# A change to a kernel

A Trainium2 kernel in raw Bass. Each change is traced through the code before it is run; then its result is given, and at the end why.

## The inputs

From the reference program:

~~~python
D_MODEL = 1024
BATCH = 1
SEQ = 256
DEPTH = 2
N_MIXERS = 4
EPS = 1e-6
MACARON_W = 0.5
D_FF = 2816
ROPE_BASE = 10000.0
REL_BUCKETS = 32
REL_MAX_DIST = 128
MLA_HEADS = 16
MLA_Q_RANK = 384
MLA_KV_RANK = 256
MLA_NOPE = 64
MLA_ROPE = 32
MLA_V = 64
MLA_Q_BLOCK = 128
RWKV_HEAD = 64
RWKV_HEADS = D_MODEL // RWKV_HEAD
RWKV_DECAY_LORA = 64
RWKV_A_LORA = 64
RWKV_GATE_LORA = 160
RWKV_GN_EPS = 64e-5
MOBA_HEADS = 16
MOBA_HEAD_DIM = D_MODEL // MOBA_HEADS
MOBA_BLOCK = 256
MOBA_TOPK = 3
MOBA_Q_CHUNK = 32
RET_HEADS = 4
RET_DK = D_MODEL // RET_HEADS
RET_DV = 2 * D_MODEL // RET_HEADS
RET_CHUNK = 128
RET_GN_EPS = 1e-5
DEPTH_2 = 1
CTX_LEN = 256
GRID_W = 64
MIX_WIDTH = D_MODEL
HY_WIDTH = MIX_WIDTH // 2
HG_WIDTH = MIX_WIDTH - HY_WIDTH
HG_HEADS = 4
HG_HEAD_DIM = HG_WIDTH // HG_HEADS
HY_ORDER = 2
HY_SHORT = 3
HY_BANDS = 16
HY_POS_DIM = 2 * HY_BANDS + 1
HY_FILTER_HIDDEN = 64
HY_DECAY_TARGET = 1e-2
HY_FAST_DECAY = 0.3
HY_SLOW_DECAY = 1.5
HY_WINDOW_SHIFT = 0.05
def setup_inputs(seed=0):
    out = dict(first_inputs(seed))
    for name, value in second_inputs(seed + 1).items():
        if name != "x":
            out[name + "_2"] = value
    return out
def setup_inputs(seed=0):
    import zlib
    import numpy as np
    out = dict(_drawn_inputs(seed))
    spreads = {}
    factors = {'mla_q_norm': 4.717,
     'rwkv_wd1': 4.492,
     'rwkv_wd2': 4.583,
     'rwkv_a0': 3.289,
     'rwkv_gn_b': 6.034,
     'ctx_2': 8.0,
     'c_ctx_2': 8.0,
     'norm1_g_2': 2.968,
     'hy_conv_b_2': 6.742,
     'hy_pos_b1_2': 3.593,
     'hy_freq1_2': 8.0,
     'hy_freq2_2': 8.0,
     'hy_norm_g_2': 4.83,
     'hg_lb_2': 6.098,
     'hg_norm_g_2': 6.924,
     'norm2_g_2': 5.123}
    for name, (base, spread) in spreads.items():
        noise = np.random.default_rng([zlib.crc32(name.encode()), seed]).standard_normal(out[name].shape)
        drawn = base * np.exp(spread * noise) if base else spread * noise
        out[name] = jnp.asarray(drawn.astype(out[name].dtype))
    for name, factor in factors.items():
        out[name] = (out[name] * factor).astype(out[name].dtype)
    return out
~~~

## The kernel

This version passes the check below. Parts that the changes do not touch are left out, as marked.

~~~python
from contextlib import ExitStack
import numpy as np
import concourse.bass as bass
from concourse import mybir
P = 128
D = 1024
KT = D // P
T = 256
TT = T // P
FF = 2816
FG = 256
NG = FF // FG
# ... lines 13 to 19 stand in the diff
NOPE, ROPE = 64, 32
QK = NOPE + ROPE
HD = 64
# ... lines 23 to 27 left out
GRID = 64
NE = 16
CAP = 2 * T // NE
EFF = 2048
# ... lines 32 to 38 stand in the diff
F32 = mybir.dt.float32
BF16 = mybir.dt.bfloat16
# ... lines 41 to 44 left out
def layout(sizes):
    at, out = 0, {}
# ... lines 47 to 58 left out
CON, NCON = layout([
# ... lines 60 to 66 left out
def shape_constants():
    con = np.zeros((P, NCON), np.float32)
# ... lines 69 to 81 left out
    for lev in range(NLEV):
# ... lines 83 to 122 left out
    first, last = np.log(1e-2) / 1.5, np.log(1e-2) / 0.3
# ... lines 124 to 214 left out
def build(nc, a, out):
    with ExitStack() as ctx:
# ... lines 217 to 219 left out
        def sem(name):
            if name not in sems:
                sems[name] = ctx.enter_context(nc.semaphore(name))
            return sems[name]
        ring = sb("ring", NRING * SLOT)
        xT = sb("xT", KT * T)
        hT_sq = sb("hT_sq", 2 * KT * T)
        hT, sq = hT_sq[:, 0:KT * T], hT_sq[:, KT * T:]
        vec = sb("vec", NVEC)
        con = sb("con", NCON)
# ... lines 230 to 232 left out
        coef = sb("coef", 64)
        rstd = sb("rstd", T)
        sil = sb("sil", 2 * T)
        hid = sb("hid", 2 * T)
        small = sb("small", 256)
        zeros = sb("zeros", 512, BF16)
        ARENA = 32368
# ... lines 240 to 244 left out
        ps = ctx.enter_context(nc.psum_tensor("ps", [P, 8, 512], F32))
        def v(name, i=0, n=1):
            o, _ = VEC[name]
            return vec[:, o + i:o + i + n]
# ... lines 249 to 251 left out
        def ar(off, n):
            assert off + n <= ARENA, (off, n)
            return arena[:, off:off + n]
        def tiles(ap, b=T):
            return ap.rearrange("p (a b) -> p a b", b=b)
        x3, h3, sq3 = (tiles(t[:, :]) for t in (xT, hT, sq))
# ... lines 258 to 260 left out
        ident, ones, blk = k("ident"), k("ones"), k("blk")
        def slot(seq):
            s = seq % NRING
            return ring[:, s * SLOT:(s + 1) * SLOT]
        def ada_slot(j):
            return tiles(ar(ADA0 + j * SLOT, SLOT), D)
        def acc(m):
            return ps[:, 2 + m // 2, (m % 2) * T:(m % 2 + 1) * T]
# ... lines 269 to 275 stand in the diff
            return ap.unsqueeze(1).to_broadcast([ap.shape[0], n, ap.shape[1]])
        m_c = tiles(ar(0, 6 * T))
        m_q = tiles(ar(1536, HEADS * T))
        m_k = tiles(ar(5632, HEADS * T))
        m_v = tiles(ar(9728, TT * D), D)
# ... lines 281 to 296 left out
        c_ab, c_ak, c_rb, c_rk, c_vs, c_bt, c_kt, c_y, c_t, c_tt = (
# ... lines 298 to 342 left out
        mix3 = h3
        y_c = tiles(ar(B1 + 8192, 3072))
        y_t = ar(B1 + 11264, 3072).rearrange("p (t c) -> p t c", t=TT)
        y_cc = tiles(ar(B1 + 4096, 1024), HYW)
# ... lines 347 to 379 stand in the diff
        block = ctx.enter_context(nc.Block())
        def slot_done(seq):
            if seq < 3:
                return "mla_in", 6
            if seq < 6:
# ... lines 385 to 406 left out
        def _(sp):
# ... lines 408 to 411 left out
            def tables():
                sp.dma_start(con[:, head:], a["con"][:, head:]).then_inc(sem("tables_landed"), 16)
                sp.dma_start(c_rows[:, D:], a["c_rows"][:, D:]).then_inc(sem("tables_landed"), 16)
            def ada_round(r, wait):
                for j in range(NADA):
                    if wait:
                        sp.wait_ge(sem("ada_used"), 4 * r - 3 + j)
                    sp.dma_start(ada_slot(j).rearrange("p a b -> p (a b)"), a["ada"][4 * r + j, :, :]) \
                        .then_inc(sem(f"ada_landed{j}"), 16)
            def ffn_group(t):
                sp.wait_ge(sem("gate_used"), t + 1)
                sp.dma_start(gate_w[:, :], a["ffn_gate"][t, :, :]).then_inc(sem("gate_landed"), 16)
                sp.wait_ge(sem("gate_up_ready"), 2 * t + 1)
                sp.dma_start(up_w[:, :], a["ffn_up"][t, :, :]).then_inc(sem("up_landed"), 16)
                sp.wait_ge(sem("down_used"), t + 1)
                sp.dma_start(down_w[:, :], a["ffn_down"][t, :, :]).then_inc(sem("down_landed"), 16)
# ... lines 428 to 432 left out
            def load(seq):
                if seq >= NRING:
# ... lines 435 to 442 stand in the diff
                if r == 0:
                    start()
            ffn(0)
            tables()
            for seq in range(SEQ_MLA, SEQ_RWKV):
# ... lines 448 to 452 left out
            sp.wait_ge(sem("rwkv_y"), KT)
            ffn(3, 0, 2)
            sp.wait_ge(sem("x_ready"), 5 * KT)
            for dst, name in ((big, "big"), (f_win, "win"), (f_pos, "pos_w"), (f_bias.rearrange("p a b -> p (a b)"), "hy_bias")):
                sp.dma_start(dst, a[name]).then_inc(sem("filter_landed"), 16)
            ffn(3, 2)
            for seq in range(SEQ_B2, SEQ_B2 + NRING):
# ... lines 460 to 490 stand in the diff
            def landed(seq):
                pe.wait_ge(sem(f"ring_landed{seq % NRING}"), 16 * (seq // NRING + 1))
            def norm(i):
                for kt in range(KT):
                    pe.wait_ge(sem("squares"), 4 * i + kt // 2 + 1)
                    last = mm(norm_sums(i), ones, sq3[:, kt, :], start=kt == 0, stop=kt == KT - 1)
                last.then_inc(sem("norm_sum"), 1)
            def h_part(i, kt):
                pe.wait_ge(sem("h_ready"), KT * (i - 1) + kt + 1)
            def open_banks(b0, signals=()):
                for b in range(4):
                    mm_ = mm(ps[:, b0 + b, :], zeros[:, 0:P], zeros[:, :], start=True, stop=False, skip_group_check=True)
                    if b < len(signals):
                        mm_.then_inc(sem(signals[b]), 1)
# ... lines 505 to 511 left out
                            pe.wait_ge(sem("gate_landed"), 16 * t + 16)
# ... lines 513 to 520 left out
                            pe.wait_ge(sem("up_landed"), 16 * t + 16)
# ... lines 522 to 545 left out
            def k_outer(out_of, seq0, rhs3, done, kts=range(KT), ready=None):
                for kt in kts:
# ... lines 548 to 551 left out
                    for m in range(KT):
                        last = mm(out_of(m), slot(seq0 + kt // 2)[:, (kt % 2) * D + m * P:(kt % 2) * D + (m + 1) * P],
                                  rhs3[:, kt, :], start=(kt == 0 and m % 2 == 0), stop=kt == KT - 1,
                                  skip_group_check=True)
# ... lines 556 to 559 left out
            def mla():
# ... lines 561 to 652 left out
                k_outer(acc, 8, m_o, "proj_slot")
            def heads(bank, lhs, rhs, start=True, stop=True):
                for kt in range(KT):
                    for r in (slice(0, 64), slice(64, 128)):
# ... lines 657 to 670 stand in the diff
                for n, (buf, o) in enumerate(((r_g, 0), (r_b, 64))):
                    pe.wait_ge(sem("rwkv_mix"), n + 1)
# ... lines 673 to 718 left out
                for p, (name, left, right) in enumerate(c_first):
                    for c in range(NCH):
# ... lines 721 to 729 left out
                        heads((4 * p + c) % 8, left[:, :, cut], k("i64") if right is None else right[:, :, cut]) \
                            .then_inc(sem("rw_first"), 1)
                for lev in range(1, 6):
                    n = 4 * (lev - 1)
                    for c in range(NCH):
# ... lines 735 to 748 stand in the diff
                    if c < NCH:
                        o = 2 + c % 2
                        heads(0, c_ak[c], c_vs[c], stop=c == 0)
# ... lines 752 to 763 left out
                        heads(1, c_tt[c], c_y[c]).then_inc(sem("rw_u"), 1)
                        pe.wait_ge(sem("rw_u_s"), c + 1)
                        if c < NCH - 1:
                            heads(4, c_bt[c], c_t[c], start=False).then_inc(sem("rw_ds"), 1)
                        heads(o, c_rb[c], c_t[c], start=False).then_inc(sem("rw_o"), 1)
# ... lines 769 to 802 left out
                    pe.wait_ge(sem("x_ready"), 6 * KT)
# ... lines 804 to 840 left out
            def hgrn():
                pe.wait_ge(sem("hg_gates"), 1)
                pe.wait_ge(sem("b2_evac"), len(B2_UNITS))
                pe.wait_ge(sem("hy_mixed"), 4)
# ... lines 845 to 882 left out
                for h in range(HGH):
                    o, e0 = half(2, h), slice(h * P, (h + 1) * P)
# ... lines 885 to 892 left out
                last.then_inc(sem("hg_out"), 1)
# ... lines 894 to 896 left out
                last.then_inc(sem("hg_out"), 1)
# ... lines 898 to 927 left out
            def hyena_back():
                pe.wait_ge(sem("hy_normed"), 1)
                for m in range(4):
                    for tt in range(TT):
                        last = tr(ps[:, 2 + m, tt * P:(tt + 1) * P], y_m[:, tt, m * P:(m + 1) * P], ident)
                    last.then_inc(sem("hy_back"), 1)
# ... lines 934 to 1011 stand in the diff
                                last = mm(ps[q:q + 32, 3, :], e_hT[:, i, 32 * n:32 * n + 32],
                                          w[:, i * D + nn * 512:i * D + (nn + 1) * 512],
# ... lines 1014 to 1030 stand in the diff
            norm(0)
            ffn(0, 1)
            norm(1)
            mla()
            norm(2)
# ... lines 1036 to 1048 left out
            hgrn()
            b2_out()
# ... lines 1051 to 1062 stand in the diff
            def copy(dst, src):
                return f(dst, src, ACT.Copy)
# ... lines 1065 to 1067 left out
            def root(buf):
                n_root[0] += 1
                act.wait_ge(sem("root_in"), n_root[0])
                f(buf, buf, ACT.Sqrt).then_inc(sem("root_out"), 1)
            n_shift = [0]
            def norm(i, ready, src=x3, dst=h3, shift=None):
                if i >= 1:
                    act.wait_ge(sem("norm_sum"), i)
                for b in range(4):
                    if ready is not None:
                        act.wait_ge(sem("x_ready"), KT * (ready - 1) + 2 * b + 2)
                    f(sq3[:, 2 * b:2 * b + 2, :], src[:, 2 * b:2 * b + 2, :], ACT.Square).then_inc(sem("squares"), 1)
                root(rstd[:, :])
                if shift is not None:
                    for m in range(KT):
                        act.wait_ge(sem("h_scaled"), KT * n_shift[0] + m + 1)
                        f(dst[:, m, :], dst[:, m, :], ACT.Identity, bias=shift[:, m:m + 1]).then_inc(sem("h_ready"), 1)
                    n_shift[0] += 1
            def modulated(i, ready, layer, s):
                at = 72 * layer + 24 * s
# ... lines 1088 to 1095 left out
            def mla():
# ... lines 1097 to 1112 left out
                def exponentials(b):
# ... lines 1114 to 1117 left out
                    for hh in range(4):
                        f(m_p0[b % 2][:, hh, :], ps[:, s, hh * P:(hh + 1) * P], ACT.Exp, bias=st[:, 8 + hh:9 + hh],
                          scale=QK ** -0.5, accum_out=st[:, 16 + hh:17 + hh]).then_inc(sem("mla_exp"), 1)
                        f(m_p1[b % 2][:, hh, :], half(s + 1, hh), ACT.Exp, bias=st[:, 12 + hh:13 + hh],
                          scale=QK ** -0.5, accum_out=st[:, 20 + hh:21 + hh]).then_inc(sem("mla_exp"), 1)
# ... lines 1123 to 1134 left out
            def heads(bank):
                return tiles(ps[:, bank, :], HD)
# ... lines 1137 to 1178 left out
                    act.wait_ge(sem("rw_Y"), n + 1)
# ... lines 1180 to 1226 left out
            def hgrn():
# ... lines 1228 to 1235 left out
                act.wait_ge(sem("hg_out"), 1)
                copy(g_F[:, 0], two(ps[:, 2:4, :])).then_inc(sem("hg_os"), 1)
                act.wait_ge(sem("hg_os"), 1)
                f(sq3[:, 0:4, :], g_F[:, 0], ACT.Square).then_inc(sem("hg_os"), 1)
                root(g_F[:, 1])
            def hyena_step(u):
# ... lines 1242 to 1246 left out
                elif u == HY_TURN:
                    for i in range(6):
                        act.wait_ge(sem("hy_turned"), i + 1)
                        copy(y_t[:, i // 3, (i % 3) * HYW:(i % 3 + 1) * HYW], ps[:, 2 + i, :]).then_inc(sem("hy_rows"), 1)
# ... lines 1251 to 1256 left out
            def hyena_back():
                for m in range(4):
                    act.wait_ge(sem("hy_back"), m + 1)
# ... lines 1260 to 1292 stand in the diff
            modulated(0, None, 0, 0)
            ffn(0)
            modulated(1, 1, 0, 1)
            act.wait_ge(sem("tables_landed"), 32)
            f(c_rows[:, D:], c_rows[:, D:], ACT.Silu).then_inc(sem("c_ready"), 1)
# ... lines 1298 to 1310 left out
            norm(6, 6)
            norm(7, 7, shift=mods[:, 144:152])
            b2_in()
            hyena_back()
            hgrn()
# ... lines 1316 to 1324 stand in the diff
            pool.wait_ge(sem("h_ready"), 5 * KT)
            for c in range(NCH):
                for buf in (c_t[c], c_tt[c]):
                    nc.gpsimd.tensor_copy(buf, bcm(k("i64"), KT)).then_inc(sem("rw_ident"), 1)
        @block.vector
        def _(dve):
            n_order = [0]
            def done(ins):
                n_order[0] += 1
                ins.then_inc(sem("dve_order"), 1)
                dve.wait_ge(sem("dve_order"), n_order[0])
            tt_, ts, stt, cp = (nc.vector.tensor_tensor, nc.vector.tensor_scalar, nc.vector.scalar_tensor_tensor,
# ... lines 1337 to 1348 left out
            def norm(i, src, dst, scale, name="h_scaled"):
                dve.wait_ge(sem("norm_sum"), i + 1)
                inverse_root(ts(rstd[:, :], norm_sums(i), 1.0 / D, EPS, ALU.mult, ALU.add), rstd[:, :])
                for m in range(KT):
                    stt(out=dst[:, m, :], in0=src[:, m, :], scalar=scale[:, m:m + 1], in1=rstd[:, :], op0=ALU.mult, op1=ALU.mult) \
                        .then_inc(sem(name), 1)
            def scale_of(at, g, src=mods, to=0):
                done(stt(out=coef[:, to:to + 8], in0=src[:, at:at + 8], scalar=1.0, in1=g, op0=ALU.add, op1=ALU.mult))
            def gate_of(at, factor):
                done(ts(coef[:, 8:16], mods[:, at:at + 8], factor, None, ALU.mult))
            n_residual = [0]
            def residual(src=None, end=None):
                for m in range(KT):
                    if end and m in (0, 2, 4):
                        dve.wait_ge(sem("out_part"), 3 * n_residual[0] + m // 2 + 1)
                    elif end and m == 6:
                        dve.wait_ge(sem(end[0]), end[1])
                    stt(out=x3[:, m, :], in0=acc(m) if src is None else src(m), scalar=coef[:, 8 + m:9 + m],
                        in1=x3[:, m, :], op0=ALU.mult, op1=ALU.add).then_inc(sem("x_ready"), 1)
                n_residual[0] += 1
# ... lines 1369 to 1474 left out
            def heads(bank):
                return tiles(ps[:, bank, :], HD)
            def rwkv():
                dve.wait_ge(sem("h_ready"), 5 * KT)
# ... lines 1479 to 1550 left out
                        dve.wait_ge(sem("rw_Z"), 4 * (lev - 1) + c + 1)
# ... lines 1552 to 1577 left out
                before = n_order[0]
# ... lines 1579 to 1581 left out
                            op1=ALU.add).then_inc(sem("dve_order"), 1)
                    if m > 0:
                        dve.wait_ge(sem("dve_order"), before + m)
# ... lines 1585 to 1700 left out
                dve.wait_ge(sem("hg_out"), 2)
# ... lines 1702 to 1704 left out
                tt_(mix3[:, 4:8, :], o, g_g, ALU.mult).then_inc(sem("hg_mixed"), 1)
            def hyena():
                rows = T // GRID
# ... lines 1708 to 1731 left out
                        last = tt_((y_m if o else y_z)[:, tt, :], ps[:, 6 + tt, :], y_t[:, tt, HYW * (o + 1):HYW * (o + 2)], ALU.mult)
                    last.then_inc(sem("hy_z"), 1)
# ... lines 1734 to 1748 stand in the diff
                done(red(e_st[:, 2:4], e_aff, AXX, ALU.add))
# ... lines 1750 to 1808 stand in the diff
                at = site(layer, s)
                scale_of(at + 8, v("norm_g", 8 * (3 * layer + s), 8))
                norm(i, x3, h3, coef[:, 0:8])
# ... lines 1812 to 1854 left out
            scale_of(8, v("norm1_g", 0, 8), src=cmods, to=16)
            norm(8, ctx3, hc3, coef[:, 16:24])
            hyena()
            hgrn()
            gate_of(144 + 16, 1.0)
# ... lines 1860 to 1871 stand in the diff
    import concourse.bacc as bacc
# ... lines 1873 to 1883 left out
~~~

## The check

Each version is built for the chip and then run in the instruction-level simulator with its race detector on. The run must end, and the outputs must be finite and agree with the reference within bounds. A version can fail by a data race, a semaphore race, a deadlock, NaN or inf, wrong values, a read of memory that it has not written, or a refusal by the build. The simulator fills memory that was never written with NaN and refuses most reads of bytes that still belong to an earlier tile.

## Change 1, to the kernel above

~~~diff
--- before.py
+++ after.py
@@ -13,7 +13,6 @@
 NFFN = 4
 SLOT = 2048
 NRING = 4
-E_RING = 6
 NADA = 4
 EPS = 1e-6
 HEADS = 16
@@ -32,7 +31,7 @@
 SEQ_MLA = 0
 SEQ_RWKV = 12
 SEQ_B2 = 32
-SEQ_MOE = 52
+SEQ_END = 52
 PER_EXPERT = 12
 ADA_FIRST = 2
 N_MODS = 72 + 72 + 48
@@ -269,7 +268,7 @@
         def half(bank, m):
             return ps[:, bank + m // 2, (m % 2) * T:(m % 2 + 1) * T]
         def norm_sums(i):
-            return ps[:, 0 if i == 10 else 7, 0:T]
+            return ps[:, 7, 0:T]
         def bc(ap, n):
             return ap.unsqueeze(2).to_broadcast([ap.shape[0], ap.shape[1], n])
         def bcm(ap, n):
@@ -347,33 +346,37 @@
         y_ss = tiles(ar(B1 + 5120, 1024), HYW)
         y_z = y_m = tiles(ar(B1 + 16384, 1024), HYW)
         HY_CONV, HY_TURN, HY_FORWARD, HY_INVERSE, HY_NORM = 6, 10, (11, 14), (13, 16), 17
-        e_h = tiles(ar(0, TT * D), D)
-        e_aff = ar(2048, TT * NE).rearrange("p (t e) -> p t e", t=TT)
-        e_rank = ar(2080, TT * NE).rearrange("p (t e) -> p t e", t=TT)
-        e_tie = ar(2112, TT * NE).rearrange("p (t e) -> p t e", t=TT)
-        e_row = ar(2144, T)
-        e_st = ar(2400, 16)
-        e_cmp = tiles(ar(8432, 8 * T))
-        e_early = tiles(ar(2672, TT * T))
-        e_sel = ar(3184, TT * NE * CAP).rearrange("p (t e c) -> p t e c", t=TT, c=CAP)
-        e_rep = ar(4208, P)
-        e_diag = tiles(ar(4336, TT * NE * P), P)
-        e_back = tiles(ar(8432, NE * T))
-        e_x = tiles(ar(12528, KT * NE * CAP), NE * CAP)
-        e_four = [ar(off, TT * NE // 2 * P).rearrange("p (t e r c) -> p t e r c", t=TT, e=NE // 2, c=CAP) for off in (10480, 0)]
-        e_xe = tiles(ar(16624, KT * CAP), CAP)
-        e_s = ar(20976, 512)
-        e_h2 = ar(21488, 512)
-        e_hT = tiles(ar(22000, 512), P)
-        e_y = ar(22512, 512)
-        e_bk = ar(23024, T)
-        E_FIRST, E_SECOND = 4, 10
+        e_sel = ar(8192, TT * NE * CAP).rearrange("p (t e c) -> p t e c", t=TT, c=CAP)
+        e_aff = ar(9216, TT * NE).rearrange("p (t e) -> p t e", t=TT)
+        e_rank = ar(9248, TT * NE).rearrange("p (t e) -> p t e", t=TT)
+        e_tie = ar(9280, TT * NE).rearrange("p (t e) -> p t e", t=TT)
+        e_row = ar(9312, T)
+        e_st = ar(9568, 16)
+        e_early = tiles(ar(9600, TT * T))
+        e_cmp = tiles(con[:, 640:640 + 8 * T])
+        e_s = ar(10112, 512)
+        e_h2 = ar(10624, 512)
+        e_hT = tiles(ar(11136, 512), P)
+        e_y = ar(11648, 512)
+        e_xe = tiles(ar(12160, KT * CAP), CAP)
+        e_bk = ar(12416, T)
+        e_wide = ar(12672, TT * P).rearrange("p (t r c) -> p t r c", t=TT, c=CAP)
+        e_pick = tiles(ar(12928, TT * CAP), CAP)
+        e_h = tiles(ar(17152, TT * D), D)
+        e_gate = ar(31488, 512)
         o_row = e_h
-        def first_tokens(kt):
-            return ps[:, kt // 4, (kt % 4) * E_FIRST * CAP:(kt % 4 + 1) * E_FIRST * CAP]
-        def e_slot(j):
-            return (ring[:, 0:2 * SLOT], ring[:, 2 * SLOT:], ar(16880, 2 * SLOT), ar(ARENA - 4 * SLOT, 2 * SLOT),
-                    ar(ARENA - 2 * SLOT, 2 * SLOT), hT_sq[:, :])[j % E_RING]
+        e_slots = [ar(n, 2 * SLOT) for n in (0, 2 * SLOT, 13056, 19200, 19200 + 2 * SLOT, 19200 + 4 * SLOT)] \
+            + [ring[:, 0:2 * SLOT], ring[:, 2 * SLOT:], hT_sq[:, :]]
+        E_RING = len(e_slots)
+        E_LANDED = [(f"ada_landed{j}", 16 * (N_MODS // 8)) for j in range(NADA)] \
+            + [(name, 16 * NFFN * NG) for name in ("gate_landed", "up_landed")] \
+            + [(f"ring_landed{j}", 4 * SEQ_END) for j in (0, 2, 1)]
+        def spread_room(e):
+            return half(4, e) if e < 8 else half(2, e - 8) if e < 12 else half(4, e - 12)
+        def rows(tt):
+            return ps[:, 4 + 2 * tt:6 + 2 * tt, :]
+        def picked_room(e):
+            return ps[:, 1 if e == 0 else 2, 0:KT * CAP], ps[:, 1 if e == 0 else 2, T:2 * T]
         CTX_AT = 4
         FILTER_AT, FILTER_STEPS = 3, 7
         assert FILTER_AT + FILTER_STEPS == NG - 1
@@ -435,8 +438,10 @@
                     name, n = slot_done(seq - NRING)
                     sp.wait_ge(sem(name), n)
                 sp.dma_start(slot(seq), a["ring_w"][seq, :, :]).then_inc(sem(f"ring_landed{seq % NRING}"), 16)
-            def expert_load(e, j):
-                sp.dma_start(e_slot(j), a["experts"][PER_EXPERT * e + j, :, :]).then_inc(sem(f"pair_landed{j % E_RING}"), 16)
+            def expert_load(n):
+                if n >= E_RING:
+                    sp.wait_ge(sem("moe_slot"), n - E_RING + 1)
+                sp.dma_start(e_slots[n % E_RING], a["experts"][n, :, :]).then_inc(sem(E_LANDED[n % E_RING][0]), 16)
             sp.dma_start(c_rows[:, 0:D], a["c_rows"][:, 0:D]).then_inc(sem("c_landed"), 16)
             for r in range(ADA_FIRST):
                 ada_round(r, r > 0)
@@ -460,31 +465,25 @@
                 load(seq)
             sp.wait_ge(sem("filter_done"), 2)
             sp.dma_start(ctx3.rearrange("p a b -> p (a b)"), a["ctxT"]).then_inc(sem("ctx_landed"), 16)
-            for seq in range(SEQ_B2 + NRING, SEQ_MOE):
+            for seq in range(SEQ_B2 + NRING, SEQ_END):
                 load(seq)
-            sp.wait_ge(sem("hg_mixed"), 1)
-            for j in range(2, E_RING - 1):
-                expert_load(0, j)
-            for j in range(2):
-                sp.wait_ge(sem("proj_slot"), 8 + 2 * j + 2)
-                expert_load(0, j)
-            sp.wait_ge(sem("x_ready"), 8 * KT)
+            sp.wait_ge(sem("hy_mixed"), 4)
             sp.dma_start(e_early.rearrange("p a b -> p (a b)"), a["earlier"]).then_inc(sem("early_landed"), 16)
-            sp.wait_ge(sem("e_turned"), 2)
-            expert_load(0, E_RING - 1)
-            with sp.Fori(0, NE - 1) as e:
-                for j in range(E_RING, PER_EXPERT):
-                    sp.wait_ge(sem("moe_slot"), PER_EXPERT * e + (j - E_RING + 1))
-                    expert_load(e, j)
-                for j in range(E_RING):
-                    sp.wait_ge(sem("moe_slot"), PER_EXPERT * e + (PER_EXPERT - E_RING + j + 1))
-                    expert_load(e + 1, j)
-            for j in range(E_RING, PER_EXPERT):
-                sp.wait_ge(sem("moe_slot"), PER_EXPERT * (NE - 1) + j - E_RING + 1)
-                expert_load(NE - 1, j)
-            sp.wait_ge(sem("row_ready"), 1)
-            sp.dma_start(out.rearrange("(t p) n -> p t n", p=P), o_row).then_inc(sem("out_stored"), 16)
-            sp.wait_ge(sem("out_stored"), 16)
+            for n in range(2):
+                expert_load(n)
+            sp.wait_ge(sem("hg_out"), 1)
+            for n in range(2, 6):
+                expert_load(n)
+            for n in range(6, 8):
+                sp.wait_ge(sem("proj_slot"), 8 + 2 * (n - 6) + 2)
+                expert_load(n)
+            sp.wait_ge(sem("e_turned"), 3)
+            for n in range(8, PER_EXPERT * NE):
+                expert_load(n)
+            for tt in range(TT):
+                sp.wait_ge(sem("row_ready"), tt + 1)
+                sp.dma_start(out[tt * P:(tt + 1) * P, :], o_row[:, tt, :]).then_inc(sem("out_stored"), 16)
+            sp.wait_ge(sem("out_stored"), 16 * TT)
         @block.tensor
         def _(pe):
             mm, tr = nc.tensor.matmul, nc.tensor.transpose
@@ -657,14 +656,6 @@
                         last = mm(ps[r, bank, kt * HD:(kt + 1) * HD], lhs[r, kt, :], rhs[r, :] if len(rhs.shape) == 2 else rhs[r, kt, :],
                                   start=start and (stop or kt == 0), stop=stop, skip_group_check=True)
                 return last
-            def blocks(bank, lhs, rhs, to=None):
-                for kt in range(KT):
-                    for q in range(4) if to is None else (0, 2):
-                        r, i, j, o = (q, q % 2, q % 2, q) if to is None else (q, 1, 0, q + 1) if to == "below" else (q + 1, 0, 1, q)
-                        r, o = slice(32 * r, 32 * r + 32), slice(32 * o, 32 * o + 32)
-                        last = mm(ps[o, bank, kt * HD + 32 * j:kt * HD + 32 * j + 32], lhs[r, kt, 32 * i:32 * i + 32],
-                                  rhs[r, kt, 32 * j:32 * j + 32], start=True, stop=True, skip_group_check=True)
-                return last
             def rwkv():
                 pe.wait_ge(sem("rwkv_mix"), 1)
                 landed(12)
@@ -735,14 +726,14 @@
                         pe.wait_ge(sem("rw_T"), n + c + 1)
                         if lev == 1:
                             pe.wait_ge(sem("rw_first_a"), 9 + c)
-                        blocks(c, c_ab[c], c_t[c], "below" if lev == 5 else None).then_inc(sem("rw_Y"), 1)
+                        heads(c, c_ab[c], c_t[c]).then_inc(sem("rw_Y"), 1)
                     for c in range(NCH):
                         pe.wait_ge(sem("rw_Ys"), n + c + 1)
                         if lev == 1:
                             pe.wait_ge(sem("rw_first_d"), 17 + c)
                         if lev < 5:
-                            blocks(c, c_tt[c], c_y[c])
-                        blocks(4 + c, c_y[c], c_tt[c], "above" if lev == 5 else None).then_inc(sem("rw_Z"), 1)
+                            heads(c, c_tt[c], c_y[c])
+                        heads(4 + c, c_y[c], c_tt[c]).then_inc(sem("rw_Z"), 1)
                 pe.wait_ge(sem("rw_T"), 6 * NCH)
                 for c in range(NCH + 1):
                     cut = slice(c * CH, (c + 1) * CH)
@@ -934,78 +925,89 @@
             def b2_out():
                 pe.wait_ge(sem("hg_mixed"), 1)
                 k_outer(lambda m: half(0, m), 48, mix3, "proj_slot", kts=range(4, KT))
-            def gather(kt, out_, e0, e1):
+            def routing():
+                for kt in range(KT):
+                    h_part(9, kt)
+                    last = mm(ps[0:NE, 4, 0:T], v("rw", kt * NE, NE), h3[:, kt, :], start=kt == 0, stop=kt == KT - 1)
+                last.then_inc(sem("e_turned"), 1)
+                pe.wait_ge(sem("e_rows"), 1)
                 for tt in range(TT):
-                    last = mm(out_, e_h[:, tt, kt * P:(kt + 1) * P],
-                              e_sel[:, tt, e0:e1, :].rearrange("p e c -> p (e c)"), start=tt == 0, stop=tt == 1)
-                last.then_inc(sem("e_gathers"), 1)
-            def routing():
-                for tt in range(TT):
-                    for kt in range(KT):
-                        h_part(9, kt)
-                        last = tr(ps[:, 2 * tt + kt // 4, (kt % 4) * P:(kt % 4 + 1) * P], h3[:, kt, tt * P:(tt + 1) * P], ident)
+                    last = tr(ps[:, 5, tt * NE:(tt + 1) * NE], e_row[0:NE, tt * P:(tt + 1) * P], ident[0:NE, 0:NE])
                 last.then_inc(sem("e_turned"), 1)
                 for tt in range(TT):
                     for kt in range(KT):
-                        last = mm(ps[:, 4, tt * NE:(tt + 1) * NE], h3[:, kt, tt * P:(tt + 1) * P], v("rw", kt * NE, NE),
-                                  start=kt == 0, stop=kt == KT - 1)
+                        last = tr(ps[:, 2 * tt + kt // 4, (kt % 4) * P:(kt % 4 + 1) * P], h3[:, kt, tt * P:(tt + 1) * P], ident)
                 last.then_inc(sem("e_turned"), 1)
                 pe.wait_ge(sem("e_aff"), 2)
                 for tt in range(TT):
-                    last = tr(ps[0:NE, 5, tt * P:(tt + 1) * P], e_aff[:, tt, :], ident)
+                    last = tr(ps[0:NE, 6, tt * P:(tt + 1) * P], e_aff[:, tt, :], ident)
                 last.then_inc(sem("e_aff_t"), 1)
-                pe.wait_ge(sem("e_rows"), 3)
+                pe.wait_ge(sem("e_rows"), 4)
+                spread(range(0, 12))
+            def spread(es):
+                for e in es:
+                    if e >= 12:
+                        pe.wait_ge(sem("e_ranked"), (e | 1) - 11)
+                    mm(spread_room(e), ident[0:NE, e:e + 1].to_broadcast([NE, P]), e_row[0:NE, :], start=True, stop=True) \
+                        .then_inc(sem("e_spread"), 1)
+            def picked(e):
+                pe.wait_ge(sem("moe_pick"), e + 1)
+                x_out, back_out = picked_room(e)
+                for kt in range(KT):
+                    for tt in range(TT):
+                        last = mm(x_out[:, kt * CAP:(kt + 1) * CAP], e_h[:, tt, kt * P:(kt + 1) * P], e_pick[:, tt, :],
+                                  start=tt == 0, stop=tt == 1)
+                for tt in range(TT):
+                    last = tr(back_out[:, tt * P:(tt + 1) * P], e_wide[:, tt, :, :].rearrange("p r c -> p (r c)"), ident)
+                last.then_inc(sem("moe_back"), 1)
+            def along_rows(out_of, name_of):
+                for kt in range(KT):
+                    o = out_of(kt)
+                    last = mm(o, name_of(kt).to_broadcast([P, o.shape[0]]), ident, start=True, stop=True)
+                last.then_inc(sem("row_consts"), 1)
+            def experts():
+                def weights(n):
+                    name, before = E_LANDED[n % E_RING]
+                    pe.wait_ge(sem(name), before + 16 * (n // E_RING + 1))
+                    return e_slots[n % E_RING]
+                picked(0)
+                spread(range(12, NE))
                 for e in range(NE):
-                    if e == E_SECOND:
-                        pe.wait_ge(sem("e_select"), 1)
-                        for kt in range(KT):
-                            gather(kt, first_tokens(kt), 0, E_FIRST)
-                    mm(half(0, e), ident[0:NE, e:e + 1].to_broadcast([NE, P]), e_row[0:NE, :], start=True, stop=True) \
-                        .then_inc(sem("e_spread"), 1)
-            def way_back():
-                pe.wait_ge(sem("e_select"), 3 + 2 * P // CAP)
-                for e in range(NE):
-                    if e % 2 == 0 and e >= 4:
-                        pe.wait_ge(sem("e_back"), e // 2 - 1)
-                    for tt in range(TT):
-                        last = mm(half(2, e % 4)[:, tt * P:(tt + 1) * P],
-                                  e_four[e // (NE // 2)][:, tt, e % (NE // 2), :, :].rearrange("p r c -> p (r c)"),
-                                  e_diag[:, tt * NE + e, :], start=True, stop=True)
-                    if e % 2:
-                        last.then_inc(sem("e_gathers"), 1)
-                pe.wait_ge(sem("e_back"), NE // 2)
-            def experts():
-                def expert(e, first=False):
-                    def weights(j):
-                        pe.wait_ge(sem(f"pair_landed{j % E_RING}"), 16 * (PER_EXPERT // E_RING) * e + 16 * (j // E_RING + 1))
-                        return e_slot(j)
+                    n0 = PER_EXPERT * e
                     pe.wait_ge(sem("moe_x"), e + 1)
                     for part in range(2):
+                        if e == 0 and part == 1:
+                            pe.wait_ge(sem("moe_bk"), 1)
+                        if e == 1 and part == 0:
+                            pe.wait_ge(sem("row_consts_s"), 3)
                         for kt in range(KT):
                             if kt % 2 == 0:
-                                pair = weights(4 * part + kt // 2)
-                            w = pair[:, (kt % 2) * SLOT:(kt % 2 + 1) * SLOT]
+                                w = weights(n0 + 4 * part + kt // 2)
                             for n in range(4):
-                                last = mm(ps[32 * n:32 * n + 32, part, :], e_xe[:, kt, :], w[:, n * 512:(n + 1) * 512],
+                                last = mm(ps[32 * n:32 * n + 32, part, :], e_xe[:, kt, :],
+                                          w[:, (kt % 2) * SLOT + n * 512:(kt % 2) * SLOT + (n + 1) * 512],
                                           start=kt == 0, stop=kt == KT - 1, skip_group_check=True)
                             if kt % 2 == 1:
                                 last.then_inc(sem("moe_slot"), 1)
-                    if first:
-                        pe.wait_ge(sem("e_select"), 3)
-                        for kt in range(KT):
-                            if kt >= 4:
-                                pe.wait_ge(sem("e_gather"), KT + kt - 3)
-                            gather(kt, ps[:, 4 + kt % 4, 0:(NE - E_FIRST) * CAP], E_FIRST, NE)
-                        way_back()
-                        pe.wait_ge(sem("e_gather"), 2 * KT)
-                        open_banks(4)
+                    pe.wait_ge(sem("moe_bk"), e + 1)
                     pe.wait_ge(sem("moe_h"), e + 1)
                     for i in range(4):
                         last = tr(ps[:, 2, i * P:(i + 1) * P], e_h2[:, i * P:(i + 1) * P], ident)
                     last.then_inc(sem("moe_turned"), 1)
+                    if e == 0:
+                        along_rows(lambda kt: ps[64 * (kt // 4):64 * (kt // 4) + 64, 3, (kt % 4) * P:(kt % 4 + 1) * P],
+                                   lambda kt: coef[:, 8 + kt:9 + kt])
+                        along_rows(lambda kt: ps[:, kt // 4, (kt % 4) * P:(kt % 4 + 1) * P], lambda kt: v("final_g2", kt))
+                        for tt in range(TT):
+                            for kt in range(KT):
+                                mm(rows(tt)[:, kt // 4, (kt % 4) * P:(kt % 4 + 1) * P], x3[:, kt, tt * P:(tt + 1) * P], ident,
+                                   start=kt % 4 == 0, stop=True, skip_group_check=True)
+                        pe.wait_ge(sem("row_consts_s"), 1)
                     pe.wait_ge(sem("moe_hT"), e + 1)
                     for n in range(4):
-                        w = weights(8 + n)
+                        if n == 2 and e < NE - 1:
+                            picked(e + 1)
+                        w = weights(n0 + 8 + n)
                         for i in range(4):
                             for nn in range(2):
                                 q = 64 * nn + 32 * (i % 2)
@@ -1014,17 +1016,14 @@
                                           start=n == 0 and i < 2, stop=n == 3 and i >= 2, skip_group_check=True)
                         last.then_inc(sem("moe_slot"), 1)
                     pe.wait_ge(sem("moe_y"), e + 1)
-                    if first:
-                        pe.wait_ge(sem("e_back"), NE // 2 + 1)
-                    for i in range(4):
+                    for tt in range(TT):
                         for nn in range(2):
                             r = slice(64 * nn, 64 * nn + 64)
-                            last = mm(half(4, 4 * nn + i), e_y[r, i * P:(i + 1) * P], e_bk[r, :],
+                            last = mm(rows(tt)[:, nn, :], e_bk[r, tt * P:(tt + 1) * P], e_y[r, :],
                                       start=False, stop=True, skip_group_check=True)
-                    last.then_inc(sem("moe_o"), 1)
-                expert(0, first=True)
-                with pe.Fori(1, NE) as e:
-                    expert(e)
+                        if e == NE - 1:
+                            last.then_inc(sem("rows_ready"), 1)
+                    last.then_inc(sem("moe_o"), 1) if e < NE - 1 else None
             pe.wait_ge(sem("zeros"), 1)
             open_banks(2, ("gate_used", "gate_up_ready", "down_used"))
             pe.wait_ge(sem("start_landed"), 48)
@@ -1051,12 +1050,6 @@
             norm(9)
             routing()
             experts()
-            norm(10)
-            for tt in range(TT):
-                for kt in range(KT):
-                    h_part(10, kt)
-                    last = tr(ps[:, 2 * tt + kt // 4, (kt % 4) * P:(kt % 4 + 1) * P], h3[:, kt, tt * P:(tt + 1) * P], ident)
-            last.then_inc(sem("row_turned"), 1)
         @block.scalar
         def _(act):
             f = nc.scalar.activation
@@ -1260,33 +1253,44 @@
                     f(mix3[:, m, :], ps[:, 2 + m, 0:T], ACT.Copy, scale=v("hy_norm_g", m)).then_inc(sem("hy_mixed"), 1)
             def routing():
                 act.wait_ge(sem("e_turned"), 1)
-                copy(e_h, ps[:, 0:4, :].rearrange("p (t b) c -> p t (b c)", t=TT)).then_inc(sem("e_rows"), 1)
+                copy(e_row[0:NE, :], ps[0:NE, 4, 0:T]).then_inc(sem("e_rows"), 1)
                 act.wait_ge(sem("e_aff"), 1)
                 f(e_aff, e_aff, ACT.Exp).then_inc(sem("e_rows"), 1)
+                act.wait_ge(sem("e_turned"), 3)
+                copy(e_h, ps[:, 0:4, :].rearrange("p (t b) c -> p t (b c)", t=TT)).then_inc(sem("e_rows"), 1)
                 act.wait_ge(sem("e_aff_t"), 1)
-                copy(e_row[0:NE, :], ps[0:NE, 5, 0:T]).then_inc(sem("e_rows"), 1)
-                for kt in range(KT):
-                    act.wait_ge(sem("e_gathers"), 4 * (kt // 4) + 4)
-                    copy(e_x[:, kt, 0:E_FIRST * CAP], first_tokens(kt)).then_inc(sem("e_gather"), 1)
+                copy(e_row[0:NE, :], ps[0:NE, 6, 0:T]).then_inc(sem("e_rows"), 1)
+            def picked(e):
+                x_out, back_out = picked_room(e)
+                act.wait_ge(sem("moe_back"), e + 1)
+                copy(e_xe, tiles(x_out, CAP)).then_inc(sem("moe_x"), 1)
+                if e > 0:
+                    act.wait_ge(sem("moe_o"), e)
+                copy(e_bk, back_out).then_inc(sem("moe_bk"), 1)
             def experts():
-                def expert(e, first=False):
+                picked(0)
+                for e in range(NE):
                     act.wait_ge(sem("moe_slot"), PER_EXPERT * e + 4)
                     f(e_s, ps[:, 0, :], ACT.Silu).then_inc(sem("moe_silu"), 1)
-                    if first:
-                        for kt in range(KT):
-                            act.wait_ge(sem("e_gathers"), KT + kt + 1)
-                            copy(e_x[:, kt, E_FIRST * CAP:], ps[:, 4 + kt % 4, 0:(NE - E_FIRST) * CAP]).then_inc(sem("e_gather"), 1)
-                        for b in range(NE // 2):
-                            act.wait_ge(sem("e_gathers"), 2 * KT + b + 1)
-                            copy(e_back[:, 2 * b:2 * b + 2, :], ps[:, 2 + b % 2, :].rearrange("p (h t) -> p h t", t=T)) \
-                                .then_inc(sem("e_back"), 1)
+                    if e == NE - 1:
+                        f(e_st[:, 8:9], e_st[:, 4:5], ACT.Sqrt)
                     act.wait_ge(sem("moe_turned"), e + 1)
                     copy(e_hT, ps[:, 2, :].rearrange("p (i c) -> p i c", c=P)).then_inc(sem("moe_hT"), 1)
-                    act.wait_ge(sem("moe_slot"), PER_EXPERT * e + PER_EXPERT)
-                    copy(e_y, ps[:, 3, :]).then_inc(sem("moe_y"), 1)
-                expert(0, first=True)
-                with act.Fori(1, NE) as e:
-                    expert(e)
+                    if e == 0:
+                        act.wait_ge(sem("row_consts"), 1)
+                        copy(e_gate, ps[:, 3, :]).then_inc(sem("row_consts_s"), 1)
+                        act.wait_ge(sem("row_consts"), 2)
+                        copy(sil[:, :], ps[:, 0, :]).then_inc(sem("row_consts_s"), 1)
+                        copy(hid[:, :], ps[:, 1, :]).then_inc(sem("row_consts_s"), 1)
+                    if e < NE - 1:
+                        picked(e + 1)
+                for tt in range(TT):
+                    act.wait_ge(sem("rows_ready"), tt + 1)
+                    f(sq[:, tt * D:(tt + 1) * D].rearrange("p (b c) -> p b c", b=2), rows(tt), ACT.Square, scale=D ** -0.5,
+                      accum_out=e_st[:, 10 + tt:11 + tt]).then_inc(sem("row_sums"), 1)
+                for tt in range(TT):
+                    act.wait_ge(sem("row_vars"), tt + 1)
+                    f(e_st[:, 12 + tt:13 + tt], e_st[:, 12 + tt:13 + tt], ACT.Sqrt).then_inc(sem("row_roots"), 1)
             act.wait_ge(sem("c_landed"), 16)
             f(c_rows[:, 0:D], c_rows[:, 0:D], ACT.Silu).then_inc(sem("c_ready"), 1)
             act.wait_ge(sem("start_landed"), 48)
@@ -1316,9 +1320,6 @@
             norm(9, 8, shift=mods[:, 144 + 24:144 + 32])
             routing()
             experts()
-            norm(10, 9)
-            act.wait_ge(sem("row_turned"), 1)
-            copy(o_row, ps[:, 0:4, :].rearrange("p (t b) c -> p t (b c)", t=TT)).then_inc(sem("row_ready"), 1)
         @block.gpsimd
         def _(pool):
             nc.gpsimd.memset(zeros[:, :], 0.0).then_inc(sem("zeros"), 1)
@@ -1734,15 +1735,9 @@
                 dve.wait_ge(sem("hy_square"), 2)
                 inverse_root(ts(small[:, 208:210], small[:, 208:210], 1.0 / HYW, EPS, ALU.mult, ALU.add), small[:, 208:210])
                 tt_(y_m, y_m, bc(small[:, 208:210], HYW), ALU.mult).then_inc(sem("hy_normed"), 1)
-            def four_times(half_):
-                for r in range(P // CAP):
-                    cp(e_four[half_][:, :, :, r, :], e_sel[:, :, half_ * NE // 2:(half_ + 1) * NE // 2, :]) \
-                        .then_inc(sem("e_select"), 1)
-            def tokens(at):
-                cp(e_xe, e_x[:, :, at]).then_inc(sem("moe_x"), 1)
             def routing():
                 dve.wait_ge(sem("e_turned"), 2)
-                lg = ps[:, 4, 0:TT * NE].rearrange("p (t e) -> p t e", t=TT)
+                lg = ps[:, 5, 0:TT * NE].rearrange("p (t e) -> p t e", t=TT)
                 done(red(e_st[:, 0:2], lg, AXX, ALU.max))
                 tt_(e_aff, lg, bc(e_st[:, 0:2], NE), ALU.subtract).then_inc(sem("e_aff"), 1)
                 dve.wait_ge(sem("e_rows"), 2)
@@ -1750,59 +1745,58 @@
                 done(nc.vector.reciprocal(e_st[:, 4:6], e_st[:, 2:4]))
                 tt_(e_aff, e_aff, bc(e_st[:, 4:6], NE), ALU.mult).then_inc(sem("e_aff"), 1)
                 dve.wait_ge(sem("e_aff"), 2)
-                unit = e_y[:, 0:T]
+                unit = rstd[:, :]
                 done(nc.vector.memset(unit, 1.0))
                 dve.wait_ge(sem("early_landed"), 16)
                 def select(e0, e1):
-                    before = n_order[0]
                     for e in range(e0, e1):
-                        dve.wait_ge(sem("e_spread"), min(2 * (e // 2) + 2, e1))
-                        if e >= e0 + 2:
-                            dve.wait_ge(sem("dve_order"), before + e - e0 - 1)
+                        dve.wait_ge(sem("e_spread"), (e | 1) + 1)
+                        if e >= 2:
+                            dve.wait_ge(sem("e_ranked"), e - 1)
                         for tt in range(TT):
                             n = (tt + 1) * P
                             cmp = e_cmp[:, 4 * (e % 2) + 2 * tt:4 * (e % 2) + 2 * tt + 2, :]
-                            stt(out=cmp[:, 0, :], in0=half(0, e), scalar=e_aff[:, tt, e:e + 1], in1=unit, op0=ALU.is_gt,
+                            stt(out=cmp[:, 0, :], in0=spread_room(e), scalar=e_aff[:, tt, e:e + 1], in1=unit, op0=ALU.is_gt,
                                 op1=ALU.mult, accum_out=e_rank[:, tt, e:e + 1])
-                            last = stt(out=cmp[:, 1, 0:n], in0=half(0, e)[:, 0:n], scalar=e_aff[:, tt, e:e + 1],
+                            last = stt(out=cmp[:, 1, 0:n], in0=spread_room(e)[:, 0:n], scalar=e_aff[:, tt, e:e + 1],
                                        in1=e_early[:, tt, 0:n], op0=ALU.is_equal, op1=ALU.mult,
                                        accum_out=e_tie[:, tt, e:e + 1])
-                        last.then_inc(sem("dve_order"), 1)
-                    n_order[0] += e1 - e0
-                    dve.wait_ge(sem("dve_order"), n_order[0])
+                        last.then_inc(sem("e_ranked"), 1)
+                    dve.wait_ge(sem("e_ranked"), e1)
                     done(tt_(e_rank[:, :, e0:e1], e_rank[:, :, e0:e1], e_tie[:, :, e0:e1], ALU.add))
                     for tt in range(TT):
                         last = tt_(e_sel[:, tt, e0:e1], bcm(k("iota"), e1 - e0), bc(e_rank[:, tt, e0:e1], CAP), ALU.is_equal)
-                    last.then_inc(sem("e_select"), 1)
-                select(0, E_FIRST)
-                select(E_FIRST, E_SECOND)
-                dve.wait_ge(sem("e_gather"), KT)
-                tokens(slice(0, CAP))
-                select(E_SECOND, NE)
+                    done(last)
+                select(0, 1)
+                pick(0)
+                select(1, NE)
+            def pick(e):
+                cp(e_pick, e_sel[:, :, e, :])
                 for tt in range(TT):
-                    tt_(e_diag[:, tt * NE:(tt + 1) * NE, :], bcm(ident, NE), bc(e_aff[:, tt, :], P), ALU.mult)
-                dve.wait_ge(sem("e_select"), 3)
-                four_times(0)
+                    last = ts(e_wide[:, tt], bcm(e_sel[:, tt, e, :], P // CAP), e_aff[:, tt, e:e + 1], None, ALU.mult)
+                last.then_inc(sem("moe_pick"), 1)
             def experts():
-                back = e_back.rearrange("p a b -> p (a b)")
-                def gated(e):
-                    dve.wait_ge(sem("moe_slot"), PER_EXPERT * e + 4)
-                    cp(e_bk, back[:, bass.ds(T * e, T)])
+                for e in range(NE):
                     dve.wait_ge(sem("moe_slot"), PER_EXPERT * e + 8)
                     dve.wait_ge(sem("moe_silu"), e + 1)
                     tt_(e_h2, e_s, ps[:, 1, :], ALU.mult).then_inc(sem("moe_h"), 1)
-                dve.wait_ge(sem("moe_slot"), 8)
-                dve.wait_ge(sem("moe_silu"), 1)
-                tt_(e_h2, e_s, ps[:, 1, :], ALU.mult).then_inc(sem("moe_h"), 1)
-                tokens(slice(CAP, 2 * CAP))
-                dve.wait_ge(sem("e_gather"), 2 * KT)
-                four_times(1)
-                dve.wait_ge(sem("e_back"), NE // 2)
-                cp(e_bk, back[:, 0:T]).then_inc(sem("e_back"), 1)
-                with dve.Fori(1, NE - 1) as e:
-                    gated(e)
-                    tokens(bass.ds(CAP * e + CAP, CAP))
-                gated(NE - 1)
+                    if e < NE - 1:
+                        dve.wait_ge(sem("moe_back"), e + 1)
+                        pick(e + 1)
+                    if e == 0:
+                        dve.wait_ge(sem("row_consts_s"), 1)
+                    dve.wait_ge(sem("moe_slot"), PER_EXPERT * (e + 1))
+                    tt_(e_y, ps[:, 3, :], e_gate, ALU.mult).then_inc(sem("moe_y"), 1)
+                for tt in range(TT):
+                    dve.wait_ge(sem("row_sums"), tt + 1)
+                    ts(e_st[:, 12 + tt:13 + tt], e_st[:, 10 + tt:11 + tt], EPS, None, ALU.add).then_inc(sem("row_vars"), 1)
+                for tt in range(TT):
+                    dve.wait_ge(sem("row_roots"), tt + 1)
+                    done(nc.vector.reciprocal(e_st[:, 12 + tt:13 + tt], e_st[:, 12 + tt:13 + tt]))
+                    for nn, g in enumerate((sil, hid)):
+                        last = stt(out=o_row[:, tt, nn * 512:(nn + 1) * 512], in0=rows(tt)[:, nn, :],
+                                   scalar=e_st[:, 12 + tt:13 + tt], in1=g[:, :], op0=ALU.mult, op1=ALU.mult)
+                    last.then_inc(sem("row_ready"), 1)
             def site(layer, s):
                 return 72 * layer + 24 * s
             def modulated(i, layer, s, factor):
@@ -1860,12 +1854,9 @@
             mixed(2, lambda m: half(0, m))
             scale_of(144 + 32, v("norm2_g", 0, 8))
             norm(9, x3, h3, coef[:, 0:8])
+            gate_of(144 + 40, 1.0)
             routing()
             experts()
-            gate_of(144 + 40, 1.0)
-            dve.wait_ge(sem("moe_o"), NE)
-            residual(lambda m: half(4, m))
-            norm(10, x3, h3, v("final_g2", 0, 8), name="h_ready")
 INPUTS = ("con", "big", "win", "earlier", "vec", "xT", "ctxT", "c_rows", "ada", "ffn_gate", "ffn_up", "ffn_down",
           "ring_w", "experts", "pos_w", "hy_bias")
 def kernel(**inputs):
~~~

### Trace

1. Hunks in order.
- Constants: `E_RING = 6` goes, `SEQ_MOE` becomes `SEQ_END = 52`.
- `norm_sums` is always bank 7.
- Expert buffers are laid out anew. `e_cmp` is in `con[:, 640:2688]`, nine `e_slots` appear, and `E_LANDED` reuses the ada, gate, up and ring semaphores.
- SP: expert loads start at `hy_mixed`, then `hg_out`, `proj_slot` and `e_turned`, in a flat loop. Output goes as two DMAs.
- PE: `blocks` becomes `heads` in the RWKV levels. Routing, `spread`, `picked` and `along_rows` are new. The result is in token rows, in banks 4-7, and norm 10 is gone.
- ACT: `picked`, constant copies, Square sums and roots.
- DVE: `select`/`pick` per expert, `e_y` times `e_gate`, and the final scaling.

2. Arena, in floats. Slots 0 and 1 take 0-8192. `e_sel` 8192-9216, aff/rank/tie to 9312, `e_row` to 9568, `e_st` to 9584, `e_early` 9600-10112, `e_s` to 10624, `e_h2` to 11136, `e_hT` to 11648, `e_y` to 12160, `e_xe` (8*32) to 12416, `e_bk` to 12672, `e_wide` to 12928, `e_pick` to 12992. Slot 2 is 13056-17152, `e_h` 17152-19200, slots 3-5 19200-31488, `e_gate` to 32000. This is under 32368 with no overlap.

3. Do the reused semaphores start from the right totals? Ada: one slot of 2048 holds two output tiles of 1024, so four slots cover 8 of 192 tiles, giving 24 rounds = `N_MODS // 8`. Gate and up: 4*11 loads. Ring: 52/4 = 13 loads, 208 = `4 * SEQ_END`. The wait for n=9 on `ada_landed0` is 384+32, for its second expert load. All match.

4. Can an expert increment meet an older wait? n=6 goes on `ring_landed0` after `proj_slot` >= 10, when PE has consumed seq 48 and 49. n=7 waits for 12, after 50 and 51. n=8 on `ring_landed1` waits for `e_turned` 3. From n=9, `moe_slot >= n - 8` means that PE passed the wait on load n-9. For n=191 the wait is 183. Each expert gives 4+4+4 = 12 increments, so slot and count agree. `hT_sq` (n=8) is overwritten after all router matmuls and transposes of h3.

5. Early loads. After `hy_mixed` 4, DMAs write 0-8192 and 9600-10112; after `hg_out` 1 they write 13056-17152 and 19200-31488, while ACT still writes `g_F` and DVE still reads `g_g`. The offsets of `g_F`, `g_g` and the other HGRN buffers are on lines left out. The new map leaves 17152-19200 and 10112-13056 untouched until routing. No printed line shows a clash, and none proves its absence.

6. `e_cmp` in `con`: `NCON` and the places of `iota`, `ident` and `i64` are left out. `iota` is read after the first comparison, so it must be below 640 or above 2688. This stays open.

7. RWKV. Does the full 64x64 product differ from the blocks? Before level 5, `c_t` and `c_tt` are block diagonal in 32s, so the cross terms multiply zeros. At level 5 the lower-left output sums over rows 32:64 of `c_t[:, 0:32]`, also zero; any old diagonal in `c_y` meets a zero block of `c_tt`. The wanted blocks have the same values. Evacuation lines are left out, but they had to mask or skip unwritten blocks before, or copy values there that did no harm.

8. Routing counts. PE writes bank 4, `e_turned` 1; ACT copies it, `e_rows` 1; PE transposes [16,128] with a 16x16 identity into bank 5, `e_turned` 2; banks 0-3 get h3, `e_turned` 3. The exponential is `e_rows` 2, `e_h` is 3, and the new `e_row` is 4. ACT overwrites `e_row` after `e_turned` 3, so PE has read it. Spreads wait for `e_rows` 4, so banks 0-3 are evacuated, and `e_aff` 2 shows DVE finished with bank 5.

9. Spreads. Experts 0-7 use banks 4-7, 8-11 banks 2-3, 12-15 banks 4-5. DVE waits `(e | 1) + 1`, so both halves of a bank are written before a read: 2 for e=0, 10 for e=8, 16 for e=15. PE at e=12 waits `e_ranked` 2, at e=14 it waits 4, so both readers are finished. `picked(0)` needs `pick(0)`, which needs only `e_spread` 2 of the twelve already issued. No cycle.

10. Expert 0. `picked(0)` is in bank 1 and part 1 waits `moe_bk` 1. Parts in banks 0 and 1 run while DVE ranks in 2-7. `moe_h` 1 comes after all of `select`, so transposes in bank 2, constants in bank 3 and x3 in banks 4-7 find no reader. Constants in banks 0 and 1 follow the reads by Silu and `tt_`. Down products wait `row_consts_s` 1; expert 1 part 0 waits for 3.

11. Middle expert, e=7. `picked(8)` at n=2 writes bank 2 after `moe_hT` 8. It waits `moe_pick` 9, issued by DVE after `moe_h` 8 and `moe_back` 8, both met. ACT then copies `e_xe`, whose readers precede `picked(8)` in PE order (matmuls complete in program order, per the Trainium skill's TensorE page), and `e_bk` after `moe_o` 8. PE gives `moe_o` 8 after `moe_y` 8, which depends on `moe_slot` 96 and not on these two ACT copies. The next bank 2 transpose waits `moe_bk` 9. No cycle.

12. Accumulation. The Trainium skill's PSUM page says that first_mm clears the bank's bits and not its data. For x3, `start=kt % 4 == 0` clears each bank once; the other three column blocks overwrite clear bits. Later `start=False` products add. In `picked` each kt group closes before the next start. The K=64 row halves go to different banks (`nn`), so no two row tiles share a bank.

13. Values. `e_y` partitions 0-63 hold columns 0-511 and 64-127 the rest; `e_gate` has the same split. `e_bk` repeats the 32 slots four times, so each half sums both partials. `coef[8:16]` is set by `gate_of` before routing, and PE reads it after `moe_h` 1.

14. Last trip, e=15. Rows of tt=0 are complete at `rows_ready` 1; ACT reads banks 4-5 while PE writes 6-7. The last `hT_sq` load is n=188, read before `rows_ready`, so `sq` is free. `e_st[:, 4:5]`, fed to the early root, is a positive reciprocal. Mean square, EPS, root, reciprocal and gain follow, each with a wait. `e_h` was last read for `picked(15)`, so `o_row` is free. DVE reads rows(0) after `row_roots` 1, which follows both Squares. Each output DMA waits its own `row_ready`.

15. Weighing. Every printed chain closes in count and in bank. The riskiest new access is the load of slots 2-5 at `hg_out` 1 beside the HGRN tail, and next `e_cmp` over `con`. For the first the printed order is `sp.wait_ge(sem("hg_out"), 1)`; the buffer offsets remain unseen. If either failed, it would be a data race or wrong values. The forecast is a pass.

Verdict before the run: it passes the check (chance of passing: 77 in 100).

### Result

The version passed the check. It also gave the right result on a Trainium2 chip.

## Why change 1 passed

A near version failed with a semaphore race:

~~~text
SemaphoreRace: PE (I-5410) waits for semaphore $114 ring_landed0 >= 208, which can be met by SP (I-366) (incremented it to 208) and also by SP (I-380) (incremented it to 224): on hardware the wait may pass after either.
~~~

From that version to this one (the hunks that bear on the fault; 8 others are left out):

~~~diff
--- before.py
+++ after.py
@@ -370,5 +370,6 @@
         E_RING = len(e_slots)
         E_LANDED = [(f"ada_landed{j}", 16 * (N_MODS // 8)) for j in range(NADA)] \
-            + [(f"ring_landed{j}", 4 * SEQ_END) for j in range(NRING)] + [("early_landed", 16)]
+            + [(name, 16 * NFFN * NG) for name in ("gate_landed", "up_landed")] \
+            + [(f"ring_landed{j}", 4 * SEQ_END) for j in (0, 2, 1)]
         def spread_room(e):
             return half(4, e) if e < 8 else half(2, e - 8) if e < 12 else half(4, e - 12)
~~~

The easiest place to break is the reuse of completion semaphores. `ring_landed0` counts 13 ring loads, the last being seq 48, so PE's `landed(48)` needs 16 * (48 // 4 + 1) = 208.

In the near version index 4 of `E_LANDED` was `ring_landed0`. Load n=4 has no wait of its own; in the SP code printed here the last wait before it is `sp.wait_ge(sem("hg_out"), 1)`, and by the message that shows neither that PE has passed its wait for 208 nor that the increments which this wait counts have been made. The message names both increments: I-366 to 208, I-380 to 224. The first is seq 48; the second, by index and count, is expert load n=4.

Here n=4 and n=5 use `gate_landed` and `up_landed`, whose 44 FFN loads end at 704. `ring_landed0` moves to n=6, behind `sp.wait_ge(sem("proj_slot"), 8 + 2 * (n - 6) + 2)`, that is 10, when seq 48 and 49 are consumed. `ring_landed2` goes to n=7 behind 12, and `ring_landed1` to n=8 behind `e_turned` 3.

The rule comes from the message: a wait must not be one that a later, unordered increment can also meet. The Trainium skill's DMA page gives the hardware reason: DMAs in flight on one semaphore can fill each other's count.

The trace in hindsight. The forecast was right. Step 4 decided it: `ring_landed0` is incremented again only after `proj_slot` 10. Step 4 tested n=6 to 8 but not n=0 to 5, the early loads among which the near version raced; step 3 checked only their totals. Steps 5 and 6 stayed open on left-out HGRN offsets and the constant layout. Step 7 leaned on left-out evacuation lines ("had to mask or skip"). The simulator pass and the right chip result support all three without showing those lines.

To carry over. When DMA loads take over a semaphore from an earlier stream, check the starting total and also, load by load, that the load's issue is ordered after every engine's last wait on the old count, or after the increments which that wait counts.
